# A change to a kernel

A Trainium2 kernel in raw Bass. Each change is traced through the code before it is run; then its result is given, and at the end why.

## The inputs

From the reference program:

~~~python
D_MODEL = 1024
BATCH = 1
SEQ = 1024
DEPTH = 2
DEC_BATCH = 8
DEC_SEQ = 1
PAST_LEN = 2048
PAGE_SIZE = 128
A_HEADS = 4
A_DK = 128
A_DV = 128
HGRN_CHUNK = 64
B_HEADS = 8
B_KV_HEADS = 2
B_GROUP = B_HEADS // B_KV_HEADS
B_HD = 64
L_CMP = 32
D_CMP = 16
CMP_HID = 64
L_SLC = 64
N_SEL = 16
WINDOW = 512
Q_BLOCK = 128
SEL_FORCE = 1e9
CONV_DIM = D_MODEL
CONV_W = 3
D_FF = 2816
EPS = 1e-6
N_A = (DEPTH + 1) // 2
N_C = DEPTH // 2
AB_MIX = A_HEADS * A_DV + B_HEADS * B_HD
KV_W = 2 * B_KV_HEADS * B_HD
AB_SPLIT = (A_HEADS * A_DK, A_HEADS * A_DK, A_HEADS * A_DV, A_HEADS * A_DV,
            B_HEADS * B_HD, KV_W, KV_W, KV_W, 3 * B_HEADS)
AB_IN = sum(AB_SPLIT)
kernel_name = 'hgrn2_nsa_shortconv_convffn_step'
_drawn_inputs = setup_inputs
def setup_inputs(seed: int = 0) -> dict:
    key = jax.random.key(seed)
    ks = iter(jax.random.split(key, 32))
    def nrm(shape, scale):
        return jax.random.normal(next(ks), shape, jnp.float32) * scale
    def gain(shape):
        return 1.0 + nrm(shape, 0.05)
    n_pages = PAST_LEN // PAGE_SIZE
    n_used = DEC_BATCH * n_pages
    n_pool = (5 * n_used + 3) // 4
    wb = min(WINDOW, PAST_LEN)
    page_table = jax.random.permutation(next(ks), n_pool)[:n_used].reshape(DEC_BATCH, n_pages).astype(jnp.int32)
    return {
        'x_prompt': nrm((BATCH, SEQ, D_MODEL), 1.0),
        'x_sample': nrm((DEC_BATCH, DEC_SEQ, D_MODEL), 1.0),
        'cache_cmp_kv': nrm((n_pool, PAGE_SIZE, N_A, 2, B_KV_HEADS, B_HD), 1.0),
        'cache_slc_kv': nrm((n_pool, PAGE_SIZE, N_A, 2, B_KV_HEADS, B_HD), 1.0),
        'state_win_kv': nrm((N_A, DEC_BATCH, wb, 2, B_KV_HEADS, B_HD), 1.0),
        'state_hgrn': nrm((N_A, DEC_BATCH, A_HEADS, A_DK, A_DV), 0.5),
        'state_sconv': nrm((N_C, DEC_BATCH, CONV_W - 1, CONV_DIM), 1.0),
        'state_ffn': nrm((DEPTH, DEC_BATCH, CONV_W - 1, 2 * D_FF), 1.0),
        'page_table': page_table,
        'norm_mix': gain((DEPTH, D_MODEL)),
        'norm_ffn': gain((DEPTH, D_MODEL)),
        'norm_final': gain((D_MODEL,)),
        'ab_w_in': nrm((N_A, D_MODEL, AB_IN), D_MODEL ** -0.5),
        'ab_w_out': nrm((N_A, AB_MIX, D_MODEL), AB_MIX ** -0.5),
        'hgrn_lb_logits': nrm((N_A + 1, A_HEADS * A_DK), 0.5),
        'hgrn_norm': gain((N_A, A_HEADS * A_DV)),
        'cmp_pe': nrm((N_A, 2, L_CMP, B_HD), 0.5),
        'cmp_w1': nrm((N_A, 2, L_CMP * B_HD, CMP_HID), (L_CMP * B_HD) ** -0.5),
        'cmp_w2': nrm((N_A, 2, CMP_HID, B_HD), CMP_HID ** -0.5),
        'c_w_in': nrm((N_C, D_MODEL, 3 * CONV_DIM), D_MODEL ** -0.5),
        'c_conv': nrm((N_C, CONV_W, CONV_DIM), CONV_W ** -0.5),
        'c_w_out': nrm((N_C, CONV_DIM, D_MODEL), CONV_DIM ** -0.5),
        'ffn_up': nrm((DEPTH, D_MODEL, 2 * D_FF), D_MODEL ** -0.5),
        'ffn_conv': nrm((DEPTH, CONV_W, 2 * D_FF), CONV_W ** -0.5),
        'ffn_down': nrm((DEPTH, D_FF, D_MODEL), D_FF ** -0.5),
    }
def setup_inputs(seed=0):
    import zlib
    import numpy as np
    out = dict(_drawn_inputs(seed))
    spreads = {}
    factors = {}
    for name, (base, spread) in spreads.items():
        noise = np.random.default_rng([zlib.crc32(name.encode()), seed]).standard_normal(out[name].shape)
        drawn = base * np.exp(spread * noise) if base else spread * noise
        out[name] = __import__('jax').numpy.asarray(drawn.astype(out[name].dtype))
    for name, factor in factors.items():
        out[name] = (out[name] * factor).astype(out[name].dtype)
    return out
~~~

## The kernel

This version passes the check below. Parts that the changes do not touch are left out, as marked.

~~~python
from contextlib import ExitStack, contextmanager
import numpy as np
# ... lines 3 to 8 stand in the diff
AX_X = mybir.AxisListType.X
ds = bass.ds
P = 128
D = 1024
KD = D // P
T = 1024
NB = 8
TT = T + NB
NC = T // P
TN = 3
TW = TT // TN
FF = 2816
KF = FF // P
KH = KF // 2
HA = 4
LEV = 7
HB, HD = 8, 64
# ... lines 26 to 34 left out
NSEL = 16
EPS = 1e-6
# ... lines 37 to 42 stand in the diff
    def up(self, instruction):
        instruction.then_inc(self.sem, 1)
        self.k += 1
    def settle(self):
        self.engine.wait_ge(self.sem, self.base + self.k)
    def link(self, instruction):
        self.up(instruction)
        self.settle()
    @contextmanager
    def turns(self, count, per):
        start = self.base + self.k
        with self.engine.Fori(0, count) as i:
            self.base, self.k = i * per + start, 0
            yield i
            assert self.k == per, f"the body raises {self.k} times, not {per}"
        self.base, self.k = start + count * per, 0
def at(i, per, first):
    return first if i is None else i * per + first
HEAD_TILES = 5
HEAD_PS = HEAD_TILES + 1 + 1 + NC + 1
PLAN = {}
PLAN_N = {}
def plan():
    u, w = 2, 0
    for name, tiles, chunks in (
        ("norm0", 1, 0), ("heads", HA * HEAD_PS, HA * HEAD_TILES), ("kv", 12, 6), ("gates", 1, 0),
        ("squeeze", 2 * (NB + 1), 0), ("sample", 8, 0),
        ("mix_out", KD, KD), ("norm1", 1, 0), ("up0", 2 * KF, 2 * KF), ("down0", KD, 2 * KD), ("norm2", 1, 0),
        ("conv_in", 3 * KD, 3 * KD), ("conv_out", KD, KD), ("norm3", 1, 0), ("up1", 2 * KF, 2 * KF), ("down1", KD, 2 * KD),
        ("norm4", 1, 0),
    ):
        PLAN[name] = (u, w)
        PLAN_N[name] = tiles
# ... lines 76 to 81 left out
def program(nc, x, wk8, wdn, small, cst, hmask, s_hgrn, wgate, pages, cmp_t, slc_kt, slc_v, win_kt, win_v, state_win,
            w1, w2, pe_t, csn, bias_w, bias_s, tri, table, table_c, s_ff, w_ff, s_sc, w_sc,
            o_y, o_hgrn_p, o_hgrn_s, o_cmp_p, o_slc_p, o_win_p, o_cmp_s, o_slc_s, o_win_s, o_sc, o_ff):
    with ExitStack() as ctx:
        def sb(name, shape, dt=F32):
            return ctx.enter_context(nc.sbuf_tensor(name, shape, dt))
        def sem(name):
            return ctx.enter_context(nc.semaphore(name))
        xT = sb("xT", [P, KD, TT])
        hT = sb("hT", [P, KD, TT])
        W = sb("W", [P, 2, WCH])
        R = sb("R", [P, 31900])
        sm = sb("sm", [P, NORMS * KD + 12])
        lb = sb("lb", [P, 5, HA])
        cs = sb("cs", [P, 4, P])
        eps = sb("eps", [P, 8])
# ... lines 98 to 100 left out
        def reg(at0, *shape):
            n = 1
            for s in shape:
                n *= s
            v = R[:, at0:at0 + n]
            if len(shape) == 2:
                v = v.rearrange("p (a b) -> p a b", b=shape[1])
            if len(shape) == 3:
                v = v.rearrange("p (a b c) -> p a b c", b=shape[1], c=shape[2])
            return v
        mix = reg(0, KD, TT)
# ... lines 112 to 123 left out
        S = reg(o + 15120, P)
# ... lines 125 to 151 left out
        SCO, RANK, SELB = (reg(30856 + n * NBLK, NBLK)[0:64] for n in range(3))
# ... lines 153 to 162 left out
        TAB, TABC = reg(15416, T + 640), reg(17080, NC, 64)
        SS = reg(17592, 3, 1792)
# ... lines 165 to 171 stand in the diff
        FS = reg(o, 2 * KF, 2, NB)
        FW = reg(o + 704, 2 * KF, 3)
        FO = reg(o + 836, 2 * KF, 2 * (NB + 1))
        CSS = reg(o + 1628, KD, 2, NB)
# ... lines 176 to 181 stand in the diff
        w_in = [sem(f"w_in{n}") for n in range(2)]
        ps_full = sem("ps_full")
        ps_free = [sem(f"ps_free{n}") for n in range(2)]
        sq_here = sem("sq_here")
        acc_here = sem("acc_here")
        h_here = sem("h_here")
# ... lines 188 to 207 left out
        half_used = sem("half_used")
# ... lines 209 to 241 left out
        pv_full = sem("pv_full")
        pv_free = sem("pv_free")
# ... lines 244 to 247 left out
        up_in = sem("up_in")
        y_here = sem("y_here")
        silu_here = sem("silu_here")
        z_here = sem("z_here")
        u_here = sem("u_here")
        st_here = sem("st_here")
        out_y = sem("out_y")
# ... lines 255 to 260 stand in the diff
        def wide(u):
            return bank(u)[:, :, 0:TW]
        def three(v):
            return v.rearrange("p (n m) -> p n m", n=TN)
        def wait_full(e, u, i=None, per=0):
            e.wait_ge(ps_full, at(i, per, u - 1))
        def wait_free(e, u, i=None, per=0):
            e.wait_ge(ps_free[u % 2], at(i, per // 2, u // 2))
        def wait_emptied(e, u, i=None, per=0):
            wait_free(e, u + 2, i, per)
        block = ctx.enter_context(nc.Block())
        U_N0, _ = PLAN["norm0"]
        U_H, W_H = PLAN["heads"]
        HP2, HT2 = 2 * HEAD_PS, 2 * HEAD_TILES
        U_KV, W_KV = PLAN["kv"]
# ... lines 276 to 281 stand in the diff
        groups = [-(-(i + 1 + min(i + 1, 5) + 1) // 4) for i in range(NC)]
        def blocks(i):
            wide_ones = ([("slc", t, (NC - 1 - i + t) * P) for t in range(i + 1)]
                         + [("win", t, T + (4 - i + t) * P) for t in range(max(0, i - 4), i + 1)])
            return wide_ones[:1] + [("cmp", 0, T + 640)] + wide_ones[1:]
        units = [(i, j, half) for i in range(NC) for j in range(HA) for half in range(2)]
        group_at = [0]
        for i, _, _ in units:
# ... lines 290 to 300 left out
        def pages_of(engine, first, what, dst, signal, free=lambda: None):
            with engine.Fori(0, NPG // 4) as j:
                pages = [engine.value_load(pg[0:1, ds(first + j * 4 + n, 1)], min_val=0, max_val=NPOOL - 1)
                         for n in range(4)]
                for n, page in enumerate(pages):
                    if n == 0:
                        free()
                    src = what[ds(page, 1)]
                    src = src.rearrange("a p b -> p a b" if len(what.shape) == 3 else "a p k b -> p (a k) b")
                    engine.dma_start(dst(j * 4 + n), src).then_inc(signal, 16)
# ... lines 311 to 317 left out
        def slc_pages(engine, b):
# ... lines 319 to 323 left out
            with engine.Fori(0, NB // 2 - 1) as i:
                pages_of(engine, i * (2 * NPG) + (b + 2) * NPG, slc_kt, key, kb_in[b],
                         lambda: engine.wait_ge(kb_used, at(i, 2, b + 1)))
            engine.wait_ge(rank_done, 1)
            pages_of(engine, b * NPG, slc_v, value, vb_in[b])
# ... lines 329 to 334 stand in the diff
                sp.dma_start(xT[:, k, :], x[:, k, :]).then_inc(x_in[k], 16)
            sp.dma_start(cs[:, :, :], cst).then_inc(c_in, 16)
            sp.dma_start(sm[:, :], small).then_inc(c_in, 16)
# ... lines 338 to 340 left out
            for w in range(2):
                sp.dma_start(W[:, w, 0:D], wk8[w]).then_inc(w_in[w], 16)
            with sp.Fori(0, HA // 2) as i:
                for hh in range(2):
                    for k in range(HEAD_TILES):
                        w = W_H + hh * HEAD_TILES + k
                        wait_full(sp, U_H + hh * HEAD_PS + k, i, HP2)
                        sp.dma_start(W[:, w % 2, 0:D].unsqueeze(1),
                                     wk8[ds(i * HT2 + (w + 2), 1)].rearrange("a p n -> p a n")
                                     ).then_inc(w_in[w % 2], 16)
            for n in range(6):
                wait_full(sp, kv_tile[n])
                sp.dma_start(W[:, n % 2, 0:D], wk8[W_KV + n + 2]).then_inc(w_in[n % 2], 16)
# ... lines 354 to 362 left out
            sp.wait_ge(mix_here, HA)
# ... lines 364 to 373 left out
            wait_full(sp, U_S + 7)
# ... lines 375 to 405 stand in the diff
            states(0)
# ... lines 407 to 433 stand in the diff
            sp.wait_ge(nat_out, 16 * 6)
# ... lines 435 to 439 left out
        def _(pool):
            pool.memset(eps[:, 0:1], EPS).then_inc(ps_free[0], 1)
            pool.memset(eps[:, 1:2], 0.0).then_inc(ps_free[1], 1)
            pool.memset(eps[:, 2:3], 0.0).then_inc(acc_here, 2)
            pool.memset(eps[:, 3:4], 0.0).then_inc(sn_out, 16)
# ... lines 445 to 450 stand in the diff
                    h = i * 2 + hh
                    pool.dma_start(SL, s_hgrn[:, ds(h, 1)].rearrange("b a k v -> k (b a) v")).then_inc(sl_in, 16)
                    pool.wait_ge(f_here, at(i, 2, hh + 1))
                    pool.tensor_tensor(KT, ones[:, 0:1].to_broadcast([P, TT]), FT, ALU.subtract).then_inc(k_here, 1)
                    pool.wait_ge(k_here, at(i, 2, hh + 1))
                    wait_emptied(pool, u + 1, i, HP2)
                    for lev in range(LEV):
# ... lines 458 to 462 left out
                        pool.tensor_tensor(g[:, :, 1, :], g[:, :, 1, :], q[:, :, 1, :], ALU.mult).then_inc(g_here, 1)
                    pool.wait_ge(s_here, at(i, 2 * (NC + 1), hh * (NC + 1) + 1))
                    pool.tensor_tensor(QE, QE, QT[:, 0:T], ALU.mult)
                    pool.wait_ge(exp_here, at(i, 2 * (LEV + 2), (hh + 1) * (LEV + 2)))
                    pool.tensor_tensor(KE, KE, KT[:, 0:T], ALU.mult).then_inc(g_here, 1)
                    pool.wait_ge(sn_here, at(i, 2, hh + 1))
            pool.dma_start(o_win_s[:, 0:WIN - 1], state_win[:, 1:WIN]).then_inc(win_copied, 16)
            pool.wait_ge(mix_here, HA)
# ... lines 471 to 478 left out
            for n, (i, _, _) in enumerate(units):
# ... lines 480 to 497 stand in the diff
                    pool.wait_ge(u_here, at(i, 2, 2 * KF + n + 1))
                    o18 = CO[:, ds(t, 1), :]
                    smp = o18[:, :, 2:2 + 2 * NB].rearrange("p a (b r) -> p a b r", r=2)
# ... lines 501 to 508 stand in the diff
            act.activation(lb[:, 1:3, :], lb[:, 1:3, :], ACT.Exp).then_inc(lb_exp, 1)
            for k in range(KD):
                act.wait_ge(x_in[k], 16)
                act.wait_ge(acc_here, k + 1)
                act.activation(SQ[k % 2], xT[:, k, :], ACT.Square).then_inc(sq_here, 1)
            wait_full(act, U_N0)
            act.activation(three(RS), wide(U_N0), ACT.Sqrt, bias=eps[:, 0:1]).then_inc(ps_free[U_N0 % 2], 1)
            with act.Fori(0, HA // 2) as i:
                for hh in range(2):
# ... lines 518 to 520 left out
                    act.activation(three(FT), wide(u), ACT.Sigmoid).then_inc(ps_free[u % 2], 1)
# ... lines 522 to 524 left out
                    act.activation(three(QT), wide(u + 1), ACT.Copy).then_inc(ps_free[(u + 1) % 2], 1)
                    act.wait_ge(a_here, at(i, 2 * NC, (hh + 1) * NC))
# ... lines 527 to 538 left out
                    act.activation(three(mix[:, ds(h + HA, 1), :].rearrange("p a n -> p (a n)")), wide(u + 4), ACT.Copy,
                                   scale=HD ** -0.5).then_inc(ps_free[u % 2], 1)
# ... lines 541 to 567 left out
            def turn(n):
                u = kv_turn[n]
                wait_full(act, u)
                act.activation(turned[n], bank(u)[:, 0:2, :].rearrange("p a b -> p (a b)"), ACT.Copy)
                act.activation(SNT[0:NB, n, :], bank(u)[0:NB, 2, 0:P], ACT.Copy).then_inc(ps_free[u % 2], 1)
                wait_emptied(act, u)
                rows = turned[n].rearrange("p (c d) -> p c d", d=P)
                if n >= 4:
                    rows = rows[:, NC - WIN // P:]
                act.dma_start(kv_out[n].rearrange("(c p) d -> p c d", p=P), rows).then_inc(nat_out, 16)
                act.dma_start(kv_out_s[n], SNT[0:NB, n, :]).then_inc(snat_out, 16)
# ... lines 579 to 604 left out
            for n, (row, c) in enumerate(((PC[:, 0:NCS], 0), (SW, 2), (SX, 1))):
                act.wait_ge(sx_max, n + 1)
                act.activation(row, row, ACT.Exp, bias=NM[:, c:c + 1], accum_out=DS[:, c:c + 1]).then_inc(sx_exp, 1)
            def first(n, i, j, half):
# ... lines 609 to 613 left out
            def heads_out(pair):
                i, j = pair // HA, pair % HA
                act.wait_ge(pv_full, 2 * pair + 2)
                act.activation(mix[:, HA + j, i * P:(i + 1) * P], PS[:, 6 + pair % 2, 0:P], ACT.Copy).then_inc(pv_free, 1)
            def second(n, i, j, half):
                for g in range(groups[i]):
                    m = len(blocks(i)[4 * g:4 * g + 4])
                    act.wait_ge(t_full, group_at[n] + g + 1)
                    act.activation(PT[:, half, 4 * g * P:(4 * g + m) * P], PS[:, 4 + (group_at[n] + g) % 2, 0:m * P], ACT.Copy
                                   ).then_inc(t_free, 1)
                if half == 0 and n:
                    heads_out(n // 2 - 1)
# ... lines 626 to 670 stand in the diff
            dve.memset(ACC, 0.0).then_inc(dve_done, 1)
            own.k += 1
            dve.wait_ge(c_in, 16 * 5)
            lg = sm[:, NORMS * KD:NORMS * KD + 8].rearrange("p (a h) -> p a h", a=2)
            own.link(dve.tensor_tensor(lb[:, 0, :], lg[:, 0, :], lg[:, 1, :], ALU.max))
            dve.tensor_tensor(lb[:, 1, :], lg[:, 0, :], lb[:, 0, :], ALU.subtract)
            dve.tensor_tensor(lb[:, 2, :], lg[:, 1, :], lb[:, 0, :], ALU.subtract).then_inc(lb_sum, 1)
# ... lines 678 to 682 left out
            for k in range(KD):
                dve.wait_ge(sq_here, k + 1)
                dve.wait_ge(acc_here, k + 2)
                dve.tensor_tensor(ACC, ACC, SQ[k % 2], ALU.add).then_inc(acc_here, 1)
# ... lines 687 to 799 left out
            other, mine = SCO.unsqueeze(1).to_broadcast(square), SCO.unsqueeze(2).to_broadcast(square)
# ... lines 801 to 843 left out
            def first(n, i, j, half):
# ... lines 845 to 856 left out
            def second(n, i, j, half):
                rg = RG[:, n % 3, :]
                dve.wait_ge(ex_here, n + 1)
                dve.reciprocal(rg, DG[:, n % 3, :]).then_inc(rd_here, 1)
# ... lines 861 to 863 left out
                if i == 0:
                    dve.scalar_tensor_tensor(rg[:, 0:1], rg[:, 0:1], VALID, gate[:, 0:1], ALU.mult, ALU.mult)
                    dve.tensor_tensor(rg[:, 1:3], rg[:, 1:3], gate[:, 1:3], ALU.mult).then_inc(rg_here, 1)
                else:
                    dve.tensor_tensor(rg, rg, gate, ALU.mult).then_inc(rg_here, 1)
# ... lines 869 to 873 left out
            attention(1, first, second)
            dve.wait_ge(pv_full, len(units))
            dve.wait_ge(nat_out, 16 * 6)
            dve.wait_ge(snat_out, 16 * 6)
# ... lines 878 to 900 stand in the diff
                own.up(dve.scalar_tensor_tensor(y[:, 0:T], row[:, 0:T], weight(0), y[:, 0:T], ALU.mult, ALU.add))
                ins = dve.scalar_tensor_tensor(y[:, T:TT], old(0), weight(0), y[:, T:TT], ALU.mult, ALU.add)
                if last is None:
                    own.link(ins)
# ... lines 905 to 950 stand in the diff
                pe.wait_ge(c_in, 16 * 5)
                pe.wait_ge(acc_here, 2 + KD * (n + 1))
                wait_free(pe, u)
                for m in range(TN):
                    ins = pe.matmul(wide(u)[:, m, :], mean_d, ACC[:, m * TW:(m + 1) * TW], start=True, stop=True)
                ins.then_inc(ps_full, 1)
            def tile(u, w, src, i=None, up=0, wp=0, ready=0):
                wait_free(pe, u, i, up)
                pe.wait_ge(w_in[w % 2], at(i, 8 * wp, 16 * (w // 2 + 1)))
                for k in range(KD):
                    if ready:
                        pe.wait_ge(h_here, ready + k)
# ... lines 963 to 967 left out
            pe.wait_ge(h_here, KD)
# ... lines 969 to 1024 left out
            def turn(n):
                u = kv_turn[n]
                wait_free(pe, u)
                wait_emptied(pe, kv_tile[n])
                ps = bank(u)
                for c in range(NC):
                    pe.transpose(ps[:, c // 4, (c % 4) * P:(c % 4 + 1) * P], held[n][:, c * P:(c + 1) * P], ident)
                pe.transpose(ps[0:NB, 2, 0:P], held[n][:, T:TT], ident).then_inc(ps_full, 1)
# ... lines 1033 to 1138 left out
            def first(n, i, j, half):
# ... lines 1140 to 1180 left out
                values(groups[i] - 1).then_inc(pv_full, 1)
            wait_free(pe, U_S + 8)
# ... lines 1183 to 1227 stand in the diff
    import concourse.bacc as bacc
    from concourse.bass_utils import run_bass_kernel_spmd as run
# ... lines 1230 to 1239 left out
    chunks = []
# ... lines 1241 to 1247 left out
    three = np.stack([r(KD), KD + r(KD), 2 * KD + r(KD)], 1).reshape(-1)
# ... lines 1249 to 1265 left out
    row = r(NB * HB)
# ... lines 1267 to 1334 left out
~~~

## The check

Each version is built for the chip and then run in the instruction-level simulator with its race detector on. The run must end, and the outputs must be finite and agree with the reference within bounds. A version can fail by a data race, a semaphore race, a deadlock, NaN or inf, wrong values, a read of memory that it has not written, or a refusal by the build. The simulator fills memory that was never written with NaN and refuses most reads of bytes that still belong to an earlier tile.

## Change 1, to the kernel above

~~~diff
--- before.py
+++ after.py
@@ -3,6 +3,7 @@
 import concourse.bass as bass
 from concourse import mybir
 F32 = mybir.dt.float32
+F16 = mybir.dt.float16
 I32 = mybir.dt.int32
 ALU = mybir.AluOpType
 ACT = mybir.ActivationFunctionType
@@ -37,6 +38,7 @@
 FAR = 1e30
 WCH = KH * P
 NORMS = 5
+UNIT = 64.0
 class Chain:
     def __init__(self, engine, sem):
         self.engine, self.sem, self.base, self.k = engine, sem, 0, 0
@@ -165,7 +167,6 @@
         PT = reg(22968, 2, 14 * P)
         NG, DG, RG = (reg(26552 + 9 * n, 3, 3) for n in range(3))
         Z = reg(0, KF, TT)
-        CY = reg(0, KD, TT)
         U = [reg(WK + n * WKW, WKW) for n in range(2)]
         Y = [reg(WK + (2 + n) * WKW, TT) for n in range(2)]
         o = WK + 4 * WKW
@@ -176,6 +177,13 @@
         CSW = reg(o + 1756, KD, 3)
         CO = reg(o + 1780, KD, 2 * (NB + 1))
         SQ = [reg(WK + n * WKW + 2, TT) for n in range(2)]
+        FWD = reg(31668, 2 * KF)
+        def halves(v):
+            return v.bitcast(F16)
+        H2 = halves(hT[:, :, :].rearrange("p a b -> p (a b)")).rearrange("p (k s n) -> p k s n", s=2, n=TT)
+        Z2 = halves(reg(0, KF * TT)).rearrange("p (k s n) -> p k s n", s=2, n=TT)
+        W2H = halves(reg(28852, 2 * WCH)).rearrange("p (w s n) -> p w s n", w=2, s=2)
+        HN = reg(0, KD, TT)
         ACC, RS = reg(WK + 2 * WKW, TT), reg(WK + 3 * WKW, TT)
         x_in = [sem(f"x_in{k}") for k in range(KD)]
         c_in = sem("c_in")
@@ -255,6 +263,20 @@
         out_st = sem("out_st")
         pb_here = sem("pb_here")
         sw_here = sem("sw_here")
+        wh_here = sem("wh_here")
+        w_split = sem("w_split")
+        t_here = sem("t_here")
+        hi_here = sem("hi_here")
+        lo_even = sem("lo_even")
+        lo_odd = sem("lo_odd")
+        mix_hi = sem("mix_hi")
+        mix_a = sem("mix_a")
+        mix_b = sem("mix_b")
+        zm_here = sem("zm_here")
+        zhi_here = sem("zhi_here")
+        cy_here = sem("cy_here")
+        cy_hi = sem("cy_hi")
+        fwd_here = sem("fwd_here")
         dve_done, act_done, pool_done = sem("dve_done"), sem("act_done"), sem("pool_done")
         def bank(u):
             return PS[:, 3 * (u % 2):3 * (u % 2) + 3, :]
@@ -276,6 +298,7 @@
         U_G, _ = PLAN["gates"]
         U_C, _ = PLAN["squeeze"]
         U_S, _ = PLAN["sample"]
+        _, W_M = PLAN["mix_out"]
         kv_tile = [U_KV] + [U_KV + 2 * n - 1 for n in range(1, 6)]
         kv_turn = [U_KV + 2 * n + 2 for n in range(5)] + [U_KV + 11]
         xc_in, kb_in, vb_in = (xc_in0, xc_in1), (kb_in0, kb_in1), (vb_in0, vb_in1)
@@ -329,6 +352,20 @@
             with engine.Fori(0, NB // 2 - 1) as i:
                 pages_of(engine, i * (2 * NPG) + (b + 2) * NPG, slc_v, value, vb_in[b],
                          lambda: engine.wait_ge(vb_used, at(i, 2, b + 1)))
+        STEP, at_step = {}, 0
+        for name, steps in (("mix_out", KD), ("up0", 2 * KF), ("down0", 2 * KD), ("conv_in", 3 * KD), ("conv_out", KD),
+                            ("up1", 2 * KF), ("down1", 2 * KD)):
+            STEP[name] = at_step
+            at_step += steps
+        def split_high(act, c, i=None, per=0, width=D):
+            n = c % 2
+            act.wait_ge(w_in[n], at(i, 8 * per, 16 * ((W_M + c) // 2 + 1)))
+            act.activation(W2H[:, n, 0, 0:width], W[:, n, 0:width], ACT.Copy, scale=UNIT).then_inc(wh_here, 1)
+        def split_low(dve, c, i=None, per=0, width=D):
+            n = c % 2
+            dve.wait_ge(wh_here, at(i, per, c + 1))
+            dve.scalar_tensor_tensor(W2H[:, n, 1, 0:width], W[:, n, 0:width], UNIT, W2H[:, n, 0, 0:width],
+                                     ALU.mult, ALU.subtract).then_inc(w_split, 1)
         @block.sync
         def _(sp):
             for k in range(KD):
@@ -375,31 +412,28 @@
             sp.dma_start(TAB, table).then_inc(tab_in, 16)
             sp.dma_start(TABC, table_c).then_inc(tab_in, 16)
             sp.wait_ge(pv_full, len(units))
-            def after_tiles(u, n, index, following):
+            def after_tiles(name, index, following):
+                c, n = STEP[name], PLAN_N[name]
                 with sp.Fori(0, n // 2 - 1) as i:
                     for k in range(2):
-                        wait_full(sp, u + k, i, 2)
+                        sp.wait_ge(w_split, at(i, 2, c + k + 1))
                         sp.dma_start(W[:, k, 0:D].unsqueeze(1),
                                      wk8[ds(i * 2 + (index + 2 + k), 1)].rearrange("a p n -> p a n")
                                      ).then_inc(w_in[k], 16)
                 for k in range(2):
-                    wait_full(sp, u + n - 2 + k)
-                    if following is not None:
-                        sp.dma_start(W[:, k, 0:following.shape[2]], following[k]).then_inc(w_in[k], 16)
-            def after_down(u, tiles_before, chunks, following):
+                    sp.wait_ge(w_split, c + n - 2 + k + 1)
+                    sp.dma_start(W[:, k, 0:following.shape[2]], following[k]).then_inc(w_in[k], 16)
+            def after_down(name, chunks, following):
+                c = STEP[name]
                 with sp.Fori(0, KD - 1) as i:
-                    sp.wait_ge(half_used, at(i, 1, tiles_before + 1))
-                    sp.dma_start(W[:, 0, :].unsqueeze(1), chunks[ds(i * 2 + 2, 1)].rearrange("a p n -> p a n")
-                                 ).then_inc(w_in[0], 16)
-                    wait_full(sp, u, i, 1)
-                    sp.dma_start(W[:, 1, :].unsqueeze(1), chunks[ds(i * 2 + 3, 1)].rearrange("a p n -> p a n")
-                                 ).then_inc(w_in[1], 16)
-                sp.wait_ge(half_used, tiles_before + KD)
+                    for k in range(2):
+                        sp.wait_ge(w_split, at(i, 2, c + k + 1))
+                        sp.dma_start(W[:, k, :].unsqueeze(1), chunks[ds(i * 2 + 2 + k, 1)].rearrange("a p n -> p a n")
+                                     ).then_inc(w_in[k], 16)
                 if following is not None:
-                    sp.dma_start(W[:, 0, 0:D], following[0]).then_inc(w_in[0], 16)
-                wait_full(sp, u + KD - 1)
-                if following is not None:
-                    sp.dma_start(W[:, 1, 0:D], following[1]).then_inc(w_in[1], 16)
+                    for k in range(2):
+                        sp.wait_ge(w_split, c + 2 * KD - 1 + k)
+                        sp.dma_start(W[:, k, 0:D], following[k]).then_inc(w_in[k], 16)
             def states(layer):
                 sp.dma_start(FS, s_ff[layer]).then_inc(up_in, 16)
                 sp.dma_start(FW, w_ff[layer]).then_inc(up_in, 16)
@@ -407,27 +441,27 @@
             sp.dma_start(CSS, s_sc).then_inc(up_in, 16)
             sp.dma_start(CSW, w_sc).then_inc(up_in, 16)
             i8 = PLAN["mix_out"][1]
-            after_tiles(PLAN["mix_out"][0], KD, i8, wk8[i8 + KD:i8 + KD + 2])
+            after_tiles("mix_out", i8, wk8[i8 + KD:i8 + KD + 2])
             i8 += KD
-            after_tiles(PLAN["up0"][0], 2 * KF, i8, wdn[0, 0:2])
+            after_tiles("up0", i8, wdn[0, 0:2])
             sp.wait_ge(st_here, 2 + 2 * KF)
             sp.dma_start(o_ff[0], FO).then_inc(out_st, 16)
             i8 += 2 * KF
-            after_down(PLAN["down0"][0], 0, wdn[0], wk8[i8:i8 + 2])
+            after_down("down0", wdn[0], wk8[i8:i8 + 2])
             sp.wait_ge(out_st, 16)
             states(1)
-            after_tiles(PLAN["conv_in"][0], 3 * KD, i8, wk8[i8 + 3 * KD:i8 + 3 * KD + 2])
+            after_tiles("conv_in", i8, wk8[i8 + 3 * KD:i8 + 3 * KD + 2])
             i8 += 3 * KD
             sp.wait_ge(st_here, 2 + 2 * KF + KD)
             sp.dma_start(o_sc, CO).then_inc(out_st, 16)
-            after_tiles(PLAN["conv_out"][0], KD, i8, wk8[i8 + KD:i8 + KD + 2])
+            after_tiles("conv_out", i8, wk8[i8 + KD:i8 + KD + 2])
             i8 += KD
-            after_tiles(PLAN["up1"][0], 2 * KF, i8, wdn[1, 0:2])
+            after_tiles("up1", i8, wdn[1, 0:2])
             sp.wait_ge(st_here, 2 + 4 * KF + KD)
             sp.dma_start(o_ff[1], FO).then_inc(out_st, 16)
-            after_down(PLAN["down1"][0], KD, wdn[1], None)
+            after_down("down1", wdn[1], None)
             for k in range(KD):
-                sp.wait_ge(h_here, 4 * KD + k + 1)
+                sp.wait_ge(h_here, KD + k + 1)
                 sp.dma_start(o_y[:, k, :], hT[:, k, :]).then_inc(out_y, 16)
             sp.wait_ge(out_y, 16 * KD)
             sp.wait_ge(out_st, 16 * 3)
@@ -445,6 +479,7 @@
             pool.memset(eps[:, 4:5], 0.0).then_inc(s_out, 16)
             pool.memset(eps[:, 5:6], 0.0).then_inc(st_here, 2)
             pool.memset(eps[:, 6:7], 0.0).then_inc(z_here, 1)
+            pool.memset(eps[:, 7:8], 0.0).then_inc(cy_here, 1)
             with pool.Fori(0, HA // 2) as i:
                 for hh in range(2):
                     u = U_H + hh * HEAD_PS
@@ -480,18 +515,35 @@
                 part = SS[:, n % 3, spans(i)[0][1]]
                 pool.wait_ge(rg_here, n + 1)
                 pool.tensor_scalar(part, part, RG[:, n % 3, 1:2], None, ALU.mult).then_inc(p_here, 1)
-            def ffn_rows(before):
+                if n % 8 == 4 and n // 8 < HA:
+                    k = n // 8
+                    pool.tensor_copy(H2[:, k, 0, :], mix[:, k, :]).then_inc(mix_hi, 1)
+                    pool.wait_ge(mix_hi, k + 1)
+                    pool.tensor_tensor(H2[:, k, 1, :], mix[:, k, :], H2[:, k, 0, :], ALU.subtract).then_inc(mix_a, 1)
+            def ffn_rows(tiles, pairs):
                 with pool.Fori(0, KF // 2) as i:
-                    for n in range(4):
-                        t = i * 4 + n
-                        pool.wait_ge(u_here, at(i, 4, before + n + 1))
-                        o18 = FO[:, ds(t, 1), :]
-                        smp = o18[:, :, 2:2 + 2 * NB].rearrange("p a (b r) -> p a b r", r=2)
-                        pool.tensor_copy(o18[:, :, 0:2], U[n % 2][:, T:T + 2].unsqueeze(1))
-                        pool.tensor_copy(smp[:, :, :, 1], U[n % 2][:, T + 2:T + 2 + NB].unsqueeze(1))
-                        pool.tensor_copy(smp[:, :, :, 0], FS[:, ds(t, 1), 1, :]).then_inc(st_here, 1)
+                    for p in range(2):
+                        for n in range(2):
+                            k = 2 * p + n
+                            t = i * 4 + k
+                            pool.wait_ge(u_here, at(i, 4, tiles + k + 1))
+                            o18 = FO[:, ds(t, 1), :]
+                            smp = o18[:, :, 2:2 + 2 * NB].rearrange("p a (b r) -> p a b r", r=2)
+                            pool.tensor_copy(o18[:, :, 0:2], U[n][:, T:T + 2].unsqueeze(1))
+                            pool.tensor_copy(smp[:, :, :, 1], U[n][:, T + 2:T + 2 + NB].unsqueeze(1))
+                            pool.tensor_copy(smp[:, :, :, 0], FS[:, ds(t, 1), 1, :]).then_inc(st_here, 1)
+                        row = Z2[:, ds(i * 2 + p, 1), :, :]
+                        pool.wait_ge(zhi_here, at(i, 2, pairs + p + 1))
+                        pool.tensor_tensor(row[:, :, 1, :], Y[0].unsqueeze(1), row[:, :, 0, :], ALU.subtract
+                                           ).then_inc(z_here, 1)
+            def low_halves(norm):
+                for k in range(1, KD, 2):
+                    pool.wait_ge(hi_here, KD * (norm - 1) + k + 1)
+                    pool.tensor_tensor(H2[:, k, 1, :], HN[:, k, :], H2[:, k, 0, :], ALU.subtract).then_inc(lo_odd, 1)
             pool.wait_ge(up_in, 16 * 4)
-            ffn_rows(0)
+            low_halves(1)
+            ffn_rows(0, 0)
+            low_halves(2)
             with pool.Fori(0, KD // 2) as i:
                 for n in range(2):
                     t = i * 2 + n
@@ -501,8 +553,13 @@
                     pool.tensor_copy(o18[:, :, 0:2], U[n][:, T:T + 2].unsqueeze(1))
                     pool.tensor_copy(smp[:, :, :, 1], U[n][:, T + 2:T + 2 + NB].unsqueeze(1))
                     pool.tensor_copy(smp[:, :, :, 0], CSS[:, ds(t, 1), 1, :]).then_inc(st_here, 1)
+                    row = Z2[:, ds(t, 1), :, :]
+                    pool.wait_ge(cy_hi, at(i, 2, n + 1))
+                    pool.tensor_tensor(row[:, :, 1, :], Y[1].unsqueeze(1), row[:, :, 0, :], ALU.subtract
+                                       ).then_inc(cy_here, 1)
             pool.wait_ge(up_in, 16 * 6)
-            ffn_rows(2 * KF + KD)
+            low_halves(3)
+            ffn_rows(2 * KF + KD, KF)
         @block.scalar
         def _(act):
             act.wait_ge(lb_sum, 1)
@@ -626,45 +683,94 @@
             act.wait_ge(ob_here, 1)
             attention(1, first, second)
             heads_out(len(units) // 2 - 1)
-            def stage_squares(name, norm, tiles):
-                act.wait_ge(st_here, 2 + tiles)
-                u = PLAN[name][0]
-                with act.Fori(0, KD // 2) as i:
-                    for n in range(2):
-                        act.wait_ge(acc_here, at(i, 2, KD * norm + n + 1))
-                        wait_emptied(act, u + n, i, 2)
-                        act.activation(SQ[n].unsqueeze(1), xT[:, ds(i * 2 + n, 1), :], ACT.Square).then_inc(sq_here, 1)
+            for k in range(2):
+                split_high(act, k)
+            for k in range(HA, 2 * HA):
+                act.activation(H2[:, k, 0, :], mix[:, k, :], ACT.Copy).then_inc(mix_hi, 1)
+            def squares(k, n, norm, i):
+                act.wait_ge(acc_here, at(i, 2, KD * norm + n + 1))
+                act.activation(SQ[n].unsqueeze(1), xT[:, ds(k, 1), :], ACT.Square).then_inc(sq_here, 1)
+            def after_norm(norm):
                 u = PLAN[f"norm{norm}"][0]
                 wait_full(act, u)
                 act.activation(three(RS), wide(u), ACT.Sqrt, bias=eps[:, 0:1]).then_inc(ps_free[u % 2], 1)
+                if norm < 4:
+                    for k in range(KD):
+                        act.wait_ge(t_here, KD * (norm - 1) + k + 1)
+                        act.activation(H2[:, k, 0, :], HN[:, k, :], ACT.Copy).then_inc(hi_here, 1)
+            def stage_squares(name, norm, tiles):
+                act.wait_ge(st_here, 2 + tiles)
+                u, c = PLAN[name][0], STEP[name]
+                with act.Fori(0, KD // 2) as i:
+                    for n in range(2):
+                        wait_full(act, u + n, i, 2)
+                        split_high(act, c + n + 2, i, 2)
+                        wait_emptied(act, u + n, i, 2)
+                        squares(i * 2 + n, n, norm, i)
+                after_norm(norm)
+            def down_squares(name, norm, tiles, halves_before, last=False):
+                act.wait_ge(st_here, 2 + tiles)
+                u, c = PLAN[name][0], STEP[name]
+                def turn(i, widths):
+                    for n in range(2):
+                        if widths[n]:
+                            act.wait_ge(half_used, at(i, 2, halves_before + n + 1))
+                            split_high(act, c + 2 * n + 2, i, 4, widths[n])
+                            wait_full(act, u + n, i, 2)
+                            split_high(act, c + 2 * n + 3, i, 4, widths[n])
+                        wait_emptied(act, u + n, i, 2)
+                        squares(i * 2 + n, n, norm, i)
+                with act.Fori(0, KD // 2 - 1) as i:
+                    turn(i, (WCH, WCH))
+                turn(KD // 2 - 1, (WCH, None if last else D))
+                after_norm(norm)
             def ffn_up(name, tiles, pairs):
-                u = PLAN[name][0]
-                with act.Fori(0, KF // 2) as i:
+                u, c = PLAN[name][0], STEP[name]
+                def turn(i, widths):
                     for p in range(2):
                         for n in range(2):
-                            t = u + 2 * p + n
+                            k = 2 * p + n
+                            t = u + k
                             wait_full(act, t, i, 4)
+                            split_high(act, c + k + 2, i, 4, widths[p])
                             act.wait_ge(z_here, at(i, 2, pairs + p + 1))
                             act.wait_ge(st_here, at(i, 4, tiles + 2 * p + n + 1))
-                            act.activation(three(U[n][:, 2:2 + TT]), wide(t), ACT.Copy).then_inc(u_here, 1)
-                            act.activation(three(Y[n]), wide(t), ACT.Copy, scale=FW[:, ds(i * 4 + 2 * p + n, 1), 2]
+                            act.activation(three(U[n][:, 2:2 + TT]), wide(t), ACT.Copy, scale=1 / UNIT).then_inc(u_here, 1)
+                            act.activation(three(Y[n]), wide(t), ACT.Copy, scale=FWD[:, ds(i * 4 + k, 1)]
                                            ).then_inc(ps_free[t % 2], 1)
                         act.wait_ge(y_here, at(i, 2, pairs + p + 1))
                         act.activation(Y[0], Y[0], ACT.Silu).then_inc(silu_here, 1)
+                        act.wait_ge(zm_here, at(i, 2, pairs + p + 1))
+                        act.activation(Z2[:, ds(i * 2 + p, 1), 0, :], Y[0].unsqueeze(1), ACT.Copy).then_inc(zhi_here, 1)
+                with act.Fori(0, KF // 2 - 1) as i:
+                    turn(i, (D, D))
+                turn(KF // 2 - 1, (D, WCH))
+            def last_tap(n, sent):
+                act.wait_ge(up_in, 16 * sent)
+                act.activation(FWD, FW[:, :, 2], ACT.Copy, scale=1 / UNIT).then_inc(fwd_here, 1)
+                act.wait_ge(fwd_here, n)
             stage_squares("mix_out", 1, 0)
-            act.wait_ge(up_in, 16 * 4)
+            last_tap(1, 4)
             ffn_up("up0", 0, 0)
-            stage_squares("down0", 2, 2 * KF)
-            u = PLAN["conv_in"][0]
+            down_squares("down0", 2, 2 * KF, 0)
+            u, c = PLAN["conv_in"][0], STEP["conv_in"]
             with act.Fori(0, KD // 2) as i:
                 for n in range(2):
+                    v = u + 3 * n
+                    wait_full(act, v, i, 6)
+                    split_high(act, c + 3 * n + 2, i, 6)
                     act.wait_ge(u_here, at(i, 2, 2 * KF + n))
-                    wait_full(act, u + 3 * n, i, 6)
-                    act.activation(three(Y[0]), wide(u + 3 * n), ACT.Copy).then_inc(ps_free[(u + 3 * n) % 2], 1)
+                    act.activation(three(Y[0]), wide(v), ACT.Copy, scale=1 / UNIT).then_inc(ps_free[v % 2], 1)
+                    wait_full(act, v + 1, i, 6)
+                    split_high(act, c + 3 * n + 3, i, 6)
+                    wait_full(act, v + 2, i, 6)
+                    split_high(act, c + 3 * n + 4, i, 6)
+                    wait_emptied(act, v + 2, i, 6)
+                    act.activation(Z2[:, ds(i * 2 + n, 1), 0, :], Y[1].unsqueeze(1), ACT.Copy).then_inc(cy_hi, 1)
             stage_squares("conv_out", 3, 2 * KF + KD)
-            act.wait_ge(up_in, 16 * 6)
+            last_tap(2, 6)
             ffn_up("up1", 2 * KF + KD, KF)
-            stage_squares("down1", 4, 4 * KF + KD)
+            down_squares("down1", 4, 4 * KF + KD, KD, last=True)
         @block.vector
         def _(dve):
             own = Chain(dve, dve_done)
@@ -878,23 +984,51 @@
             for n in range(2):
                 ins = dve.memset(U[n][:, 0:2], 0.0)
             ins.then_inc(pad_here, 1)
+            for k in range(2):
+                split_low(dve, k)
+            dve.wait_ge(mix_a, HA)
+            for k in range(HA, 2 * HA):
+                dve.wait_ge(mix_hi, k + 1)
+                dve.tensor_tensor(H2[:, k, 1, :], mix[:, k, :], H2[:, k, 0, :], ALU.subtract).then_inc(mix_b, 1)
+            def add_tile(u, k, n, norm, i):
+                wait_full(dve, u + n, i, 2)
+                t = xT[:, ds(k, 1), :].rearrange("p a (n m) -> p (a n) m", n=TN)
+                dve.scalar_tensor_tensor(t, wide(u + n), 1 / UNIT, t, ALU.mult, ALU.add).then_inc(ps_free[(u + n) % 2], 1)
+                dve.wait_ge(sq_here, at(i, 2, KD * norm + n + 1))
+                dve.wait_ge(acc_here, at(i, 2, KD * norm + n + 2))
+                dve.tensor_tensor(ACC, ACC, SQ[n], ALU.add).then_inc(acc_here, 1)
+            def normed(norm):
+                wait_emptied(dve, PLAN[f"norm{norm}"][0])
+                own.link(dve.reciprocal(RS, RS))
+                for k in range(KD):
+                    to = HN if norm < 4 else hT
+                    dve.scalar_tensor_tensor(to[:, k, :], xT[:, k, :], sm[:, norm * KD + k:norm * KD + k + 1], RS,
+                                             ALU.mult, ALU.mult).then_inc(t_here if norm < 4 else h_here, 1)
+                    if norm < 4 and k % 2:
+                        dve.wait_ge(hi_here, KD * (norm - 1) + k)
+                        dve.tensor_tensor(H2[:, k - 1, 1, :], HN[:, k - 1, :], H2[:, k - 1, 0, :], ALU.subtract
+                                          ).then_inc(lo_even, 1)
             def residual(name, norm):
-                u = PLAN[name][0]
+                u, c = PLAN[name][0], STEP[name]
                 own.link(dve.memset(ACC, 0.0))
                 with dve.Fori(0, KD // 2) as i:
                     for n in range(2):
-                        wait_full(dve, u + n, i, 2)
-                        t = xT[:, ds(i * 2 + n, 1), :].rearrange("p a (n m) -> p (a n) m", n=TN)
-                        dve.tensor_tensor(t, t, wide(u + n), ALU.add).then_inc(ps_free[(u + n) % 2], 1)
-                        dve.wait_ge(sq_here, at(i, 2, KD * norm + n + 1))
-                        dve.wait_ge(acc_here, at(i, 2, KD * norm + n + 2))
-                        dve.tensor_tensor(ACC, ACC, SQ[n], ALU.add).then_inc(acc_here, 1)
-                u = PLAN[f"norm{norm}"][0]
-                wait_emptied(dve, u)
-                own.link(dve.reciprocal(RS, RS))
-                for k in range(KD):
-                    dve.scalar_tensor_tensor(hT[:, k, :], xT[:, k, :], sm[:, norm * KD + k:norm * KD + k + 1], RS,
-                                             ALU.mult, ALU.mult).then_inc(h_here, 1)
+                        split_low(dve, c + n + 2, i, 2)
+                        add_tile(u, i * 2 + n, n, norm, i)
+                normed(norm)
+            def down_residual(name, norm, last=False):
+                u, c = PLAN[name][0], STEP[name]
+                own.link(dve.memset(ACC, 0.0))
+                def turn(i, widths):
+                    for n in range(2):
+                        if widths[n]:
+                            for k in range(2):
+                                split_low(dve, c + 2 * n + 2 + k, i, 4, widths[n])
+                        add_tile(u, i * 2 + n, n, norm, i)
+                with dve.Fori(0, KD // 2 - 1) as i:
+                    turn(i, (WCH, WCH))
+                turn(KD // 2 - 1, (WCH, None if last else D))
+                normed(norm)
             def taps(y, row, old, weight, last=None):
                 own.up(dve.scalar_tensor_tensor(y[:, 0:T], row[:, 1:1 + T], weight(1), y[:, 0:T], ALU.mult, ALU.add))
                 own.link(dve.scalar_tensor_tensor(y[:, T:TT], old(1), weight(1), y[:, T:TT], ALU.mult, ALU.add))
@@ -905,46 +1039,53 @@
                 else:
                     ins.then_inc(last, 1)
             def ffn_up(name, tiles, pairs):
-                u = PLAN[name][0]
-                with own.turns(KF // 2, 14) as i:
+                u, c = PLAN[name][0], STEP[name]
+                def turn(i, widths):
                     for p in range(2):
                         for n in range(2):
                             t = 2 * p + n
+                            split_low(dve, c + t + 2, i, 4, widths[p])
                             wait_emptied(dve, u + t, i, 4)
                             dve.wait_ge(u_here, at(i, 4, tiles + t + 1))
                             taps(Y[n], U[n], lambda r: FS[:, ds(i * 4 + t, 1), r, :].rearrange("p a b -> p (a b)"),
                                  lambda r: FW[:, ds(i * 4 + t, 1), r], None if n else y_here)
                         dve.wait_ge(silu_here, at(i, 2, pairs + p + 1))
-                        dve.tensor_tensor(Z[:, ds(i * 2 + p, 1), :], Y[0].unsqueeze(1), Y[1].unsqueeze(1), ALU.mult
-                                          ).then_inc(z_here, 1)
+                        dve.tensor_tensor(Y[0], Y[0], Y[1], ALU.mult).then_inc(zm_here, 1)
+                with own.turns(KF // 2 - 1, 14) as i:
+                    turn(i, (D, D))
+                turn(KF // 2 - 1, (D, WCH))
             residual("mix_out", 1)
             ffn_up("up0", 0, 0)
             dve.wait_ge(z_here, 1 + KF)
-            residual("down0", 2)
-            u = PLAN["conv_in"][0]
+            down_residual("down0", 2)
+            u, c = PLAN["conv_in"][0], STEP["conv_in"]
             with own.turns(KD // 2, 8) as i:
                 for n in range(2):
                     t = i * 2 + n
                     v = u + 3 * n
+                    split_low(dve, c + 3 * n + 2, i, 6)
                     wait_full(dve, v + 1, i, 6)
                     wait_emptied(dve, v, i, 6)
                     dve.wait_ge(st_here, at(i, 2, 2 * KF + n + 1))
-                    dve.tensor_tensor(three(U[n][:, 2:2 + TT]), three(Y[0]), wide(v + 1), ALU.mult
-                                      ).then_inc(u_here, 1)
+                    dve.scalar_tensor_tensor(three(U[n][:, 2:2 + TT]), wide(v + 1), 1 / UNIT, three(Y[0]),
+                                             ALU.mult, ALU.mult).then_inc(u_here, 1)
+                    split_low(dve, c + 3 * n + 3, i, 6)
                     dve.wait_ge(u_here, at(i, 2, 2 * KF + n + 1))
+                    dve.wait_ge(cy_here, at(i, 2, n + 1))
                     dve.tensor_scalar(Y[1], U[n][:, 2:2 + TT], CSW[:, ds(t, 1), 2], None, ALU.mult
                                       ).then_inc(ps_free[(v + 1) % 2], 1)
                     wait_emptied(dve, v + 1, i, 6)
                     taps(Y[1], U[n], lambda r: CSS[:, ds(t, 1), r, :].rearrange("p a b -> p (a b)"),
                          lambda r: CSW[:, ds(t, 1), r])
+                    split_low(dve, c + 3 * n + 4, i, 6)
                     wait_full(dve, v + 2, i, 6)
-                    dve.tensor_tensor(CY[:, ds(t, 1), :].rearrange("p a (n m) -> p (a n) m", n=TN), three(Y[1]),
-                                      wide(v + 2), ALU.mult).then_inc(ps_free[v % 2], 1)
-            wait_emptied(dve, PLAN["conv_out"][0] - 1)
+                    dve.scalar_tensor_tensor(three(Y[1]), wide(v + 2), 1 / UNIT, three(Y[1]), ALU.mult, ALU.mult
+                                             ).then_inc(ps_free[v % 2], 1)
+            dve.wait_ge(cy_here, 1 + KD)
             residual("conv_out", 3)
             ffn_up("up1", 2 * KF + KD, KF)
             dve.wait_ge(z_here, 1 + 2 * KF)
-            residual("down1", 4)
+            down_residual("down1", 4, last=True)
         @block.tensor
         def _(pe):
             def norm(u, n):
@@ -1183,45 +1324,49 @@
             wait_free(pe, U_S + 9)
             attention(2, first, second)
             pe.wait_ge(pv_free, HA * NC)
-            def stage(name, src, count=None, source_sem=None, base=0):
-                u, w = PLAN[name]
-                n = PLAN_N[name]
-                with pe.Fori(0, n // 2) as i:
+            def product(u, n, f, src, first, last):
+                for half, others in ((0, (0, 1)), (1, (0,))):
+                    weights = W2H[:, n, half, f * P:(f + 1) * P]
+                    for m in range(TN):
+                        for other in others:
+                            ins = pe.matmul(wide(u)[:, m, :], weights, src[:, other, m * TW:(m + 1) * TW],
+                                            start=(first and half == other == 0), stop=(last and half == 1))
+                return ins
+            def stage(name, src, ready):
+                u, c = PLAN[name][0], STEP[name]
+                with pe.Fori(0, PLAN_N[name] // 2) as i:
                     for k in range(2):
                         wait_free(pe, u + k, i, 2)
-                        pe.wait_ge(w_in[(w + k) % 2], at(i, 16, 16 * ((w + k) // 2 + 1)))
+                        pe.wait_ge(w_split, at(i, 2, c + k + 1))
                         for f in range(KD):
-                            if k == 0 and source_sem is not None:
-                                pe.wait_ge(source_sem, base + f + 1)
-                            for m in range(TN):
-                                ins = pe.matmul(wide(u + k)[:, m, :], W[:, (w + k) % 2, f * P:(f + 1) * P],
-                                                src[:, f, m * TW:(m + 1) * TW], start=(f == 0), stop=(f == KD - 1))
+                            if k == 0:
+                                ready(f)
+                            ins = product(u + k, k, f, src[:, f], f == 0, f == KD - 1)
                         ins.then_inc(ps_full, 1)
             def down(name, base):
-                u, w = PLAN[name]
+                u, c = PLAN[name][0], STEP[name]
                 with pe.Fori(0, KD // 2) as i:
                     for k in range(2):
                         wait_free(pe, u + k, i, 2)
                         for n in range(2):
-                            pe.wait_ge(w_in[n], at(i, 32, 16 * ((w + 2 * k) // 2 + 1)))
+                            pe.wait_ge(w_split, at(i, 4, c + 2 * k + n + 1))
                             for f in range(KH):
                                 g = n * KH + f
                                 if k == 0:
                                     pe.wait_ge(z_here, base + g + 2)
-                                for m in range(TN):
-                                    ins = pe.matmul(wide(u + k)[:, m, :], W[:, n, f * P:(f + 1) * P],
-                                                    Z[:, g, m * TW:(m + 1) * TW], start=(g == 0), stop=(g == KF - 1))
+                                ins = product(u + k, n, f, Z2[:, g], g == 0, g == KF - 1)
                             ins.then_inc(ps_full if n else half_used, 1)
-            stage("mix_out", mix)
+            def normed(norm):
+                return lambda f: pe.wait_ge((lo_even, lo_odd)[f % 2], (norm - 1) * KD // 2 + f // 2 + 1)
+            stage("mix_out", H2, lambda f: pe.wait_ge(*((mix_a, f + 1) if f < HA else (mix_b, f - HA + 1))))
             norm(PLAN["norm1"][0], 1)
-            stage("up0", hT, source_sem=h_here, base=KD)
+            stage("up0", H2, normed(1))
             down("down0", 0)
             norm(PLAN["norm2"][0], 2)
-            stage("conv_in", hT, source_sem=h_here, base=2 * KD)
-            wait_emptied(pe, PLAN["conv_out"][0] - 1)
-            stage("conv_out", CY)
+            stage("conv_in", H2, normed(2))
+            stage("conv_out", Z2, lambda f: pe.wait_ge(cy_here, f + 2))
             norm(PLAN["norm3"][0], 3)
-            stage("up1", hT, source_sem=h_here, base=3 * KD)
+            stage("up1", H2, normed(3))
             down("down1", KF)
             norm(PLAN["norm4"][0], 4)
 def kernel(**inputs):
~~~

### Trace

1. The diff in order:
- `F16`, `UNIT = 64.0`.
- `CY` goes. New views: `FWD` at 31668, `H2` over `hT`, `Z2` over R 0.., `W2H` at 28852, `HN` at 0..
- Fourteen semaphores, `wh_here` to `fwd_here`.
- `W_M`, `STEP`, `split_high` on Scalar, `split_low` on Vector.
- Sync: weight loads wait on `w_split`; output rows wait on `h_here` at KD.
- Pool: `cy_here` memset, H2 rows 0..3 in the unit loop, low halves of Z2 and H2.
- Scalar: splits, H2 rows 4..7 from `mix`, high halves, `FWD`.
- Vector: low halves, 1/64 scaling, `zm_here`.
- Tensor: `product`, three fp16 matmuls per block, new waits.

2. Extents. `W2H` is 2*1408 = 2816 words, 28852..31668; `FWD` adds 44, to 31712, below 31900. `Z2` is 22*1032 = 22704 words. `H2` fills `hT` exactly: 8*2*1032 halves. Does `W2H` meet the attention's arrays, such as `SCO` at 30856? Scalar writes it only after `heads_out` waited `pv_full` for all 64 units. Other tenants of that region are declared in omitted lines.

3. Chunk numbering. STEP is mix_out 0, up0 8, down0 52, conv_in 68, conv_out 92, up1 100, down1 144, end 160; all even. W_M = 20+6 = 26, also even, so the slot is c%2. Scalar splits 0,1 first; mix_out gives 2..9; up0 gives 10..53, the last two with WCH; down0 gives 54..67 with WCH and 68,69 with D; conv_in gives 70..93; conv_out 94..101; up1 102..145; down1 146..159. Vector has the same list. Each `w_in` wait is 16*((26+c)//2+1), stepping 8 per chunk, which fits alternate slots.

4. Can a split overwrite W2H under the PE? Chunk 2 waits `wait_full` of the tile using chunk 0. In down0, chunk 54 waits `half_used` 1, and 55 waits the full tile. In conv_in, chunk c+3n+2 waits tile v, which used c+3n. Can a DMA overwrite W early? Chunk 2 waits `w_split` >= 1, and Vector raises that after `wh_here`, so both reads are over. Closed.

5. Does conv_in deadlock? PE tile v+2 needs count c+3n+3, raised by the first Vector split of the turn, which needs Scalar past `wait_full(v)`. Vector's second split needs Scalar past tile v+1, and the third needs tile v+2, already computable once v is emptied. It moves. In the ffn, Vector's split for t+2 needs only tile t full. `own.turns(10, 14)` raises 3+4 per pair, 14 per turn; the unrolled turn 10 adds 14 to a literal base. Closed.

6. Norm handoff. `t_here` 8(norm-1)+k+1 orders HN to Scalar. Vector at odd k waits `hi_here` 8(norm-1)+k, which covers row k-1. Pool waits k+1. PE waits `lo_even` or `lo_odd` at 4(norm-1)+f//2+1. HN shares bytes with Z2 rows 0..7: up0's tile 0 is full only after all eight low halves, so Scalar's first Z2 write is after every HN read. HN over `mix`: Vector itself waited `mix_a` 4 and `mix_hi` 8. `h_here` starts at 8 and gets 8 more at norm4, so the final wait 8+k+1 fits.

7. Y[0] and Z2. Vector multiplies into Y[0], Scalar waits `zm_here` and writes the high half, Pool waits `zhi_here` and raises `z_here`. Scalar's next Y[0] write waits that `z_here`. Y[1] in conv_in is guarded by `cy_here` t+1, starting from the memset's 1. Closed.

8. `FWD`: Scalar writes it and then reads it as a scale; `act.wait_ge(fwd_here, n)` stands between. PSUM: `start` is set once per bank m, and weight half 1 by source half 0 comes last with stop. Each Vector op has one PSUM input. 64*W is a few units, inside fp16 range. The dropped product of low parts is near 2^-22.

9. Is `mix_hi` ambiguous? Pool raises it at units 4, 12, 20, 28 with its own waits. Scalar raises 5..8 only after `pv_full` of every unit, and the values of unit 63 follow Pool's `p_here` work for that unit. Ordered. Pool reads its own H2 write only after `pool.wait_ge(mix_hi, k + 1)`.

10. Scalar's own reads of `mix`. The sequence is `heads_out(len(units) // 2 - 1)`, i.e. pair 31: i=7, j=3, writing `mix[:, 7, 896:1024]` with `.then_inc(pv_free, 1)`. Then come `split_high(act, 0)` and `split_high(act, 1)`, whose only waits are `w_in` 16*14, and then `act.activation(H2[:, k, 0, :], mix[:, k, :], ACT.Copy)` for k = 4..7. At k=7 this reads the columns just written. Is there a wait on the write's completion?

11. `pv_free` is waited by the PE (`pe.wait_ge(pv_free, HA * NC)`), not by Scalar. `w_in` 224 for both slots belongs to chunks 26 and 27, loaded by the sync queue off the kv tiles, long before pair 31. Before the k=7 copy, Scalar waits nothing that PE raises after `pv_free` 32; its first `wait_full` in mix_out comes later. Pair 30 (mix row 6, last block) is likewise unproven: the last `pv_full` wait, 64, needs only an earlier bank's release.

12. Does queue order cover this? The Trainium skill's page on VectorE says the drain does not make a same-engine read-after-write safe, names a ScalarE case too, and says a semaphore is what AWS's compiler requires there. It also measured that one intervening Vector op removed the staleness, so on silicon the two large splits may hide it; that is luck, not order. The kernel itself settles such pairs with self-waits: `own.link`, `pool.wait_ge(mix_hi, k + 1)`, `act.wait_ge(fwd_here, n)`.

13. Are there other new same-engine pairs? Vector's HN write then lo_even read is closed by `hi_here`. Scalar's Silu then Z2 copy is closed by `zm_here`. Vector's xT add then norm read is closed through `sq_here` and the sqrt. Only step 10 stays open.

14. The counts, buffers and handoffs close. The fault reached first is Scalar's copy of `mix` rows 6 and 7 right after its own `heads_out` writes with no wait between, present on every schedule. The forecast is a read-after-write race reported on `mix`; the values would probably be right otherwise.

Verdict before the run: it fails with a data race (chance of passing: 13 in 100).

### Result

The version failed with a data race.

~~~text
RaceCondition: Single-core race (core 0)
READ(R) without proper synchronization with prior op WRITE(R) which is Activation instruction #578, but this READ is only synchronized with Activation instructions through #577.
Prior Instruction I-3903 : ACT Activation wait:S[pv_full]>=64 out=[dt.float32@R_set+8120:[[31900, 128], [1, 128]]] in=[dt.float32@PS_set+3584:[[4096, 128], [1, 128]], 0, 1, 0] func=ActivationFunctionType.Copy  update:S[pv_free]++1
Current Instruction I-3911 : ACT Activation out=[dt.float16@hT_set+14448:[[16512, 128], [1, 1032]]] in=[dt.float32@R_set+7224:[[31900, 128], [1, 1032]], 0, 1, 0] func=ActivationFunctionType.Copy  update:S[mix_hi]++1
~~~

## Trying a fix

Step 10 found it. I-3903 is pair 31's `heads_out`, raising `pv_free` after writing from 7*1032+896 = 8120; I-3911 is the `k` = 7 copy, reading from 7224. Scalar needs its own wait on `pv_free` at 32, which also covers row 6.

~~~diff
--- before.py
+++ after.py
@@ -686,4 +686,5 @@
             for k in range(2):
                 split_high(act, k)
+            act.wait_ge(pv_free, HA * NC)
             for k in range(HA, 2 * HA):
                 act.activation(H2[:, k, 0, :], mix[:, k, :], ACT.Copy).then_inc(mix_hi, 1)
~~~

Each of the 32 `heads_out` calls raises `pv_free` once, and the tensor engine already waits for the same `HA * NC`, so the count is reachable and every `mix` write is over before the copies. All raises precede the wait in Scalar's own order, so no deadlock arises. The risk left is a later fault that this race hid, in the reused regions `W2H` and `H2` whose earlier tenants stand partly in left-out lines, or in the fp16 stages. Chance of passing: 77 in 100.

The patched version passed the check.

The run confirms that the added wait orders Scalar's copies after its 32 `heads_out` writes; the patched version was not run on a chip. It cures the fault and keeps the whole change, giving up only Scalar's freedom to begin those copies before the last write completes. No other printed place needs the same mend.

## Why change 1 failed

A later read on the same engine needs a wait or an explicit drain that covers the completion of the earlier write. The message applies that rule, and the code follows it in `act.wait_ge(fwd_here, n)`. Before the change the Tensor engine's `stage("mix_out", mix)` read `mix` only after `pe.wait_ge(pv_free, HA * NC)`; the new Scalar reader stands outside that wait. Whether a chip would read stale data here is not shown: two splits and three copies stand between the write and the read.

The trace in hindsight. Step 10 decided it, with the right write, read and missing wait. Step 11 is false in "Pair 30 (mix row 6, last block) is likewise unproven": pair 30's write is issued in `second` of unit 62, ahead of the write numbered #578, and the message says the read is synchronized through #577. Step 14 repeats it in "rows 6 and 7": only row 7 lacks the order. So the failing version has no such second fault. The STEP bases, 224, 64 units, 14 raises and the region sums recount correctly. Steps 2 and 9 lean partly on left-out lines, the other tenants of the region and the Tensor waits of `values`; the patched version raises no objection there in the simulator.

To carry over. When a conversion copy on the engine that produced a buffer replaces a reader on another engine, check that a wait ahead of the copy on its own engine covers the completion of the last producing write, directly or through another engine's semaphore, since a wait that only the old reader makes does not order the copy.
